# A change to a kernel

A Trainium2 kernel in raw Bass. Each change is traced through the code before it is run; then its result is given, and at the end why.

## The inputs

From the reference program:

~~~python
D_MODEL = 1024
BATCH = 1
SEQ = 512
DEPTH = 1
CHUNK = 64
HEAD_DIM = 64
A_HEADS = 4
IDX_HEADS = 4
IDX_DIM = 64
TOPK_MAX = 256
A_QBLOCK = 64
B_HEADS = 4
B_PREV_CHUNKS = 8
B_REL_PAST = 256
B_REL_FUTURE = CHUNK - 1
B_REL_SIZE = B_REL_PAST + B_REL_FUTURE + 1
C_HEADS = 4
C_KV_HEADS = 2
WINDOW = 128
C_PREV_CHUNKS = WINDOW // CHUNK - 1
D_HEADS = 4
SB_QBLOCK = 128
T5_BUCKETS = 32
T5_MAX_DIST = 128
T5_HEADS = A_HEADS + C_HEADS
N_BRANCH = 4
BRANCH_WIDTH = 4 * HEAD_DIM
D_FF = -(-(8 * D_MODEL) // (3 * 256)) * 256
ALPHA = (2 * DEPTH) ** 0.25
BETA = (8 * DEPTH) ** -0.25
LN_EPS = 1e-5
NEG_INF = -1e30
IN_WIDTH = sum(IN_SIZES)
kernel_name = 'hybrid_chunk_streaming_block'
_drawn_inputs = setup_inputs
def setup_inputs(seed: int = 0) -> dict:
    key = jax.random.key(seed)
    ks = jax.random.split(key, 14)
    def nrm(k, shape, scale):
        return jax.random.normal(k, shape, jnp.float32) * scale
    return {
        'x': nrm(ks[0], (BATCH, SEQ, D_MODEL), 1.0),
        'w_in': nrm(ks[1], (DEPTH, D_MODEL, IN_WIDTH), D_MODEL ** -0.5),
        'rel_bias_b': nrm(ks[2], (DEPTH, B_REL_SIZE, B_HEADS), 0.5),
        'sinks_c': nrm(ks[3], (DEPTH, C_HEADS), 1.0),
        'w_branch': nrm(ks[4], (DEPTH, N_BRANCH, BRANCH_WIDTH, D_MODEL), BETA * BRANCH_WIDTH ** -0.5),
        'w_out': nrm(ks[5], (DEPTH, D_MODEL, D_MODEL), BETA * D_MODEL ** -0.5),
        'ln_mix_g': 1.0 + nrm(ks[6], (DEPTH, D_MODEL), 0.02),
        'ln_mix_b': nrm(ks[7], (DEPTH, D_MODEL), 0.02),
        'w_ffn_in': nrm(ks[8], (DEPTH, D_MODEL, 2 * D_FF), D_MODEL ** -0.5),
        'w_ffn_out': nrm(ks[9], (DEPTH, D_FF, D_MODEL), BETA * D_FF ** -0.5),
        'ln_ffn_g': 1.0 + nrm(ks[10], (DEPTH, D_MODEL), 0.02),
        'ln_ffn_b': nrm(ks[11], (DEPTH, D_MODEL), 0.02),
        't5_table': nrm(ks[12], (T5_BUCKETS, T5_HEADS), 0.5),
    }
def setup_inputs(seed=0):
    import zlib
    import numpy as np
    out = dict(_drawn_inputs(seed))
    spreads = {}
    factors = {'rel_bias_b': 5.977,
     'sinks_c': 22.656,
     'ln_mix_b': 2.751,
     'ln_ffn_g': 8.556,
     'ln_ffn_b': 8.278,
     't5_table': 3.354}
    for name, (base, spread) in spreads.items():
        noise = np.random.default_rng([zlib.crc32(name.encode()), seed]).standard_normal(out[name].shape)
        drawn = base * np.exp(spread * noise) if base else spread * noise
        out[name] = jnp.asarray(drawn.astype(out[name].dtype))
    for name, factor in factors.items():
        out[name] = (out[name] * factor).astype(out[name].dtype)
    return out
~~~

## The kernel

This version passes the check below. Parts that the changes do not touch are left out, as marked.

~~~python
from contextlib import ExitStack
import concourse.bass as bass
from concourse import mybir
SEQ, D_MODEL = 512, 1024
P = 128
HEAD = 64
HEADS = 4
D_FF = 2816
ALPHA = 2.0 ** 0.25
LN_EPS = 1e-5
TOPK = 128
NEG = -1e30
TAKEN = -3e38
SCALE = HEAD ** -0.5
UNSCALE = 1.0 / SCALE
T5_HALF, T5_EXACT = 16, 8
REL_PAST, REL_FUTURE = 256, 63
CHUNK_LEN = 64
KT = D_MODEL // P
TOK = SEQ // P
CHUNK_COLS = 2048
CW = CHUNK_COLS // KT
FT = D_FF // P
PAIRS = D_FF // CW
# ... lines 25 to 37 left out
VALUE_PIECES = [(0, 1), (1, 2), (2, 4), (4, KT)]
# ... lines 39 to 41 left out
FOUT0 = FIN0 + 2 * PAIRS
N_CHUNKS = FOUT0 + FT // 2
INDEX_SLOT = 3
UNITS = ([("I", h, INDEX_SLOT + h // 2) for h in range(4)] + [("D", h, 6 + 2 * h) for h in range(4)]
# ... lines 46 to 106 left out
def layer_program(nc, stream, xT, x, t5T, relR, sinks, g1c, b1c, g1, b1, g2, b2, out):
    f32, f32r, bf16 = mybir.dt.float32, mybir.dt.float32r, mybir.dt.bfloat16
    ACT, ALU, AX = mybir.ActivationFunctionType, mybir.AluOpType, mybir.AxisListType
    K = 1024
    base = -(-nc.sbuf_base // 32) * 32
    def at(name, offset, shape, dt):
        return nc.alloc_sbuf_tensor_at(name, shape, dt, offset=base + int(offset))
    x_hi = at("x_hi", 0, [P, KT, SEQ], f32r)
    x_lo = at("x_lo", 16 * K, [P, KT, SEQ], f32r)
    raw = at("raw", 32 * K, [P, 2, CHUNK_COLS], f32)
    w_hi = at("w_hi", 48 * K, [P, 2, CHUNK_COLS], f32r)
    w_lo = at("w_lo", 64 * K, [P, 2, CHUNK_COLS], f32r)
    R = 80 * K
# ... lines 120 to 128 left out
    bias = {"A": at("bias_a", R + 53 * K, [P, HEADS, 512], f32),
# ... lines 130 to 148 left out
    resid = at("resid", R + 88 * K, [P, TOK, D_MODEL], f32)
# ... lines 150 to 155 left out
    ln_g = at("ln_g", R + 104 * K, [P, D_MODEL], f32)
    ln_b = at("ln_b", R + 108 * K, [P, D_MODEL], f32)
    swi = at("swi", R + 112 * K, [P, 2, SEQ], f32)
    result = at("result", 32 * K, [P, TOK, D_MODEL], f32)
# ... lines 160 to 168 left out
    for kinds, even_first, odd in (("ID", R + 36 * K, R + 98 * K), ("B", R + 36 * K, R + 22 * K),
                                   ("CA", R + 8 * K, R + 10 * K)):
        for kind in kinds:
            for parity, where in enumerate(((even_first, top, top + 2 * K), (odd, odd + 2 * K, odd + 4 * K))):
# ... lines 173 to 180 left out
    def tiny(name, i, shape):
        return at(name, small + 32 * i, shape, f32)
    sink_bc = tiny("sink_bc", 0, [P, HEADS])
    row_max = tiny("row_max", 1, [P, TOK])
    neg_max = tiny("neg_max", 2, [P, TOK])
    row_sum = tiny("row_sum", 3, [P, TOK])
    row_inv = tiny("row_inv", 4, [P, TOK])
    sink_exp = tiny("sink_exp", 5, [P, TOK])
    top8 = tiny("top8", 6, [P, 8])
    g1_col = tiny("g1_col", 7, [P, KT])
    b1_col = tiny("b1_col", 8, [P, KT])
    sums = tiny("sums", 9, [P, 2, TOK])
    neg_mean = tiny("neg_mean", 10, [P, TOK])
    squares = tiny("squares", 11, [P, TOK])
    deviation = at("deviation", R + 112 * K, [P, 2, D_MODEL], f32)
    var_eps = tiny("var_eps", 18, [P, TOK])
    rstd = tiny("rstd", 19, [P, TOK])
# ... lines 198 to 203 stand in the diff
    with ctx:
        banks = [ctx.enter_context(nc.psum_tensor(f"bank{i}", [P, 512], f32)) for i in range(8)]
        prod, score, obank = banks[0:4], banks[4:7], banks[7]
        def sem(name):
            return ctx.enter_context(nc.semaphore(name))
        raw_loaded = [sem("raw_loaded_even"), sem("raw_loaded_odd")]
        first_loaded = [sem(f"first_loaded{i}") for i in range(len(PIECES))]
        first_hi_ready, first_lo_ready = sem("first_hi_ready"), sem("first_lo_ready")
        begin_hi_ready, begin_values_ready = sem("begin_hi_ready"), sem("begin_values_ready")
        values_loaded = [sem(f"values_loaded{i}") for i in range(len(VALUE_PIECES))]
        values_hi_ready, values_lo_ready = sem("values_hi_ready"), sem("values_lo_ready")
        small_turned, cvw_ready = sem("small_turned"), sem("cvw_ready")
        x_loaded = [sem(f"x_loaded{i}") for i in range(len(PIECES))]
        sink_loaded, resid_loaded = sem("sink_loaded"), sem("resid_loaded")
        ln1_loaded, ln2_loaded, cols_loaded = sem("ln1_loaded"), sem("ln2_loaded"), sem("cols_loaded")
        tables_loaded, vec_stored, bias_loaded = sem("tables_loaded"), sem("vec_stored"), sem("bias_loaded")
        stored = sem("stored")
        pool_step, consts_ready, bias_ready = sem("pool_step"), sem("consts_ready"), sem("bias_ready")
        x_hi_ready, x_lo_ready = sem("x_hi_ready"), sem("x_lo_ready")
        hi_ready, lo_ready = sem("hi_ready"), sem("lo_ready")
        out_chunk_done, ffn_chunk_done, merged = sem("out_chunk_done"), sem("ffn_chunk_done"), sem("merged")
        tile_done, act_emptied, dve_emptied = sem("tile_done"), sem("act_emptied"), sem("dve_emptied")
        scores_done, stage2_done, pv_done = sem("scores_done"), sem("stage2_done"), sem("pv_done")
        relu_ready, index_used = sem("relu_ready"), sem("index_used")
        logits_ready, exp_ready, probs_ready = sem("logits_ready"), sem("exp_ready"), sem("probs_ready")
        abs_ready, soft_ready, log_ready, stick_ready = sem("abs_ready"), sem("soft_ready"), sem("log_ready"), sem("stick_ready")
        stack_hi_ready, stack_lo_ready, warm_ready = sem("stack_hi_ready"), sem("stack_lo_ready"), sem("warm_ready")
        probsT_ready, o_hi_ready, o_lo_ready = sem("probsT_ready"), sem("o_hi_ready"), sem("o_lo_ready")
        pT_hi_ready, v_hi_ready, v_lo_ready = sem("pT_hi_ready"), sem("v_hi_ready"), sem("v_lo_ready")
        o_part_ready, o_sum_ready = sem("o_part_ready"), sem("o_sum_ready")
        act_step, dve_step = sem("act_step"), sem("dve_step")
        y_hi_ready, y_lo_ready = sem("y_hi_ready"), sem("y_lo_ready")
        mix_done, mean_ready, squares_ready = sem("mix_done"), sem("mean_ready"), sem("squares_ready")
        var_ready, root_ready = sem("var_ready"), sem("root_ready")
        rstd_ready, norm_ready = sem("rstd_ready"), sem("norm_ready")
        turned, x1t_ready = sem("turned"), sem("x1t_ready")
        x1_hi_ready, x1_lo_ready, x1_scaled = sem("x1_hi_ready"), sem("x1_lo_ready"), sem("x1_scaled")
        gate_done, up_done = sem("gate_done"), sem("up_done")
# ... lines 242 to 247 stand in the diff
            if kind == "C":
                return t[:, h % 2], t[:, 2], HEAD * (h // 2)
            if kind == "I":
                return t[:, h // 2], t[:, 2], HEAD * (h % 2)
            return t[:, h // 2], t[:, 2 + h // 2], HEAD * (h % 2)
        def stack_rows(kind, h):
            row = head_rows(kind, h)[2]
            return slice(row, row + HEAD), slice(HEAD - row, 2 * HEAD - row)
        def new_keys(kind, h):
# ... lines 257 to 262 left out
        def bias_keys(kind, h, width):
            return bias[kind][:, h, 0:width][:, ::-1]
# ... lines 265 to 273 left out
        def wait_used(eng, c):
            if c < OUT0:
                eng.wait_ge(tile_done, TILE0[c + 1])
            elif c < FIN0 - 1:
                eng.wait_ge(out_chunk_done, c - OUT0 + 1)
            elif c == FIN0 - 1:
                eng.wait_ge(mix_done, 2 * TOK)
            elif c < FOUT0:
                eng.wait_ge((gate_done, up_done)[(c - FIN0) % 2], 2 * ((c - FIN0) // 2 + 1))
            else:
                eng.wait_ge(ffn_chunk_done, c - FOUT0 + 1)
        def load_values(eng, i):
            k, end = VALUE_PIECES[i]
            eng.dma_start(by_tile(raw, 0)[:, k:end, 0:CVW],
                          stream[0].rearrange("p (k n) -> p k n", k=KT)[:, k:end, 0:CVW]).then_inc(values_loaded[i], 16)
        def values_of(w, i):
            k, end = VALUE_PIECES[i]
            return by_tile(w, 0)[:, k:end, 0:P]
        @block.sync
        def _(sp):
            sp.dma_start(xraw[:, 0:1, :], xT[:, 0:1, :]).then_inc(x_loaded[0], 16)
            for i, (k, end) in enumerate(PIECES):
                s = slice(CW * k, CW * end)
                if i and k in VALUES_AT:
                    load_values(sp, VALUES_AT[k])
                sp.dma_start(raw[:, 1, s], stream[1, :, s]).then_inc(first_loaded[i], 16)
                if i:
                    sp.dma_start(xraw[:, k:end, :], xT[:, k:end, :]).then_inc(x_loaded[i], 16)
            sp.dma_start(early_raw[:], stream[2]).then_inc(raw_loaded[0], 16)
            sp.wait_ge(lo_ready, 1)
            sp.dma_start(raw[:, 1, :], stream[3]).then_inc(raw_loaded[1], 16)
            with sp.Fori(4, N_CHUNKS - 1, 2) as c:
                for j in range(2):
                    sp.wait_ge(lo_ready, c - 2 + j)
                    sp.dma_start(raw[:, j, :], stream[bass.ds(c + j, 1)].rearrange("a p n -> p (a n)")).then_inc(raw_loaded[j], 16)
            for tok in range(TOK - 1):
                sp.wait_ge(out_ready, tok + 1)
                sp.dma_start(out[tok * P:(tok + 1) * P, :], result[:, tok, :]).then_inc(stored, 16)
            sp.wait_ge(out_ready, TOK)
            sp.dma_start(out[P * (TOK - 1):, 0:512], result[:, TOK - 1, 0:512]).then_inc(stored, 16)
            sp.wait_ge(stored, 16 * (TOK + 1))
        @block.gpsimd
        def _(pool):
            steps = [0]
            def step(ins):
                steps[0] += 1
                ins.then_inc(pool_step, 1)
            def step_wait():
                pool.wait_ge(pool_step, steps[0])
# ... lines 323 to 328 stand in the diff
                pool.affine_select(out=m[:], in_=m[:], compare_op=ALU.not_equal, fill=1.0, base=0,
                                   pattern=[[-1, P]], channel_multiplier=1)
            pool.affine_select(out=not_causal[:], in_=not_causal[:], compare_op=ALU.is_gt, fill=NEG, base=0,
                               pattern=[[1, P]], channel_multiplier=-1).then_inc(consts_ready, 1)
            pool.wait_ge(x_loaded[-1], 16)
            pool.wait_ge(raw_loaded[0], 16)
            pool.dma_start(t5_sb[:], t5T).then_inc(tables_loaded, 16)
            pool.dma_start(rel_sb[:], relR).then_inc(tables_loaded, 16)
            pool.dma_start(sink_bc[:], bass.AP(sinks.tensor, sinks.offset, [[0, P], [1, HEADS]])).then_inc(sink_loaded, 16)
            pool.dma_start(g1_col[:], g1c).then_inc(cols_loaded, 16)
# ... lines 339 to 341 left out
            for a, b, bucket in t5_ranges(lo, P):
                first, end = VL - (b - lo), VL - (a - lo)
                step(pool.tensor_scalar(vec_t5[:, first:end], t5_sb[:, bucket:bucket + 1].to_broadcast([2 * HEADS, b - a]),
                                              UNSCALE, 1.0, ALU.mult, ALU.mult))
            n_rel = REL_PAST + REL_FUTURE + 1
            after = VL - (-REL_PAST - lo + n_rel)
            for a, b, src in ((0, after, rel_sb[:, n_rel - 1:n_rel].to_broadcast([HEADS, after])),
                              (after, after + n_rel, rel_sb[:, ::-1]),
                              (after + n_rel, VL, rel_sb[:, 0:1].to_broadcast([HEADS, VL - after - n_rel]))):
                step(pool.tensor_scalar(vec_rel[:, a:b], src, UNSCALE, 1.0, ALU.mult, ALU.mult))
            step_wait()
# ... lines 353 to 355 left out
            for tile, row, width in ((bias["B"], 2 * HEADS, 512), (bias["C"], HEADS, 256), (bias["A"], 0, 512)):
                first = vec_dram.offset + row * VL + 1
                pool.dma_start(tile[:], bass.AP(vec_dram.tensor, first, [[1, P], [VL, HEADS], [1, width]])).then_inc(bias_loaded, 16)
            pool.wait_ge(bias_loaded, 16 * 3)
            for t in ("A", "B"):
                pool.memset(bias[t][0:CHUNK_LEN, :, 0:CHUNK_LEN], NEG * UNSCALE)
            pool.memset(bias["C"][0:CHUNK_LEN, :, 0:CHUNK_LEN], NEG * UNSCALE)
            pool.memset(bias["C"][0:CHUNK_LEN, :, 256 - CHUNK_LEN:256], NEG * UNSCALE)
            pool.memset(bias["C"][CHUNK_LEN:P, :, 256 - 2 * CHUNK_LEN:256], NEG * UNSCALE).then_inc(bias_ready, 1)
            pool.wait_ge(merged, 8 * (len(BRANCH_ORDER) - 1))
            pool.dma_start(resid[:], x.rearrange("(t p) n -> p t n", p=P)).then_inc(resid_loaded, 16)
            wait_used(pool, N_SLOTS - 1)
# ... lines 368 to 386 stand in the diff
            def step(ins):
                steps[0] += 1
                ins.then_inc(act_step, 1)
            def step_wait():
                act.wait_ge(act_step, steps[0])
            def high(c):
                s = c % 2
                act.wait_ge(raw_loaded[s], 16 * (c // 2))
                if c >= 2:
                    wait_used(act, c - 2)
                act.activation(w_hi[:, s, :], raw[:, s, :], ACT.Copy).then_inc(hi_ready, 1)
            def empty_tile(c, j):
# ... lines 399 to 402 left out
                if kind == "G":
                    branch, quarter = what
                    if what == SLOTS[-1][1]:
                        act.activation(probs[:, 512 * j:512 * (j + 1)], src[:], ACT.Tanh, scale=0.5).then_inc(act_emptied, 1)
# ... lines 407 to 412 left out
                    ins = act.activation(gates[:, 2 * quarter + j, :], src[:], ACT.Tanh, scale=0.5)
                elif kind == "W":
                    ins = act.activation(gates[:, j, :], src[:], ACT.Copy)
# ... lines 416 to 426 left out
            def y_high(k):
                act.wait_ge(merged, 8 * (len(BRANCH_ORDER) - 2) + k + 1)
                act.activation(y_hi[:, k, :], y[:, k, :], ACT.Copy, scale=0.5).then_inc(y_hi_ready, 1)
            def index_relu(n):
                h = UNITS[n][1]
                for b, r in enumerate((3, 2, 1)):
# ... lines 433 to 436 left out
                    act.activation(probs[:, b * 512 + col:b * 512 + col + width], score[b][:, col:col + width],
                                   ACT.Relu, scale=SCALE * 0.5).then_inc(relu_ready, 1)
            def stick_log(n):
                act.wait_ge(pv_done, pv_before(n))
                for b in range(3):
                    w = bank_width("D", b)
                    act.wait_ge(scores_done, score_banks_before(n) + b + 1)
                    act.activation(probsT[:, b * 512:b * 512 + w], score[b][:, 0:w], ACT.Abs, scale=SCALE).then_inc(abs_ready, 1)
# ... lines 445 to 452 left out
            def stick_weights(n):
                for b in range(3):
                    s = slice(b * 512, b * 512 + bank_width("D", b))
                    act.wait_ge(log_ready, 3 * d_before(n) + b + 1)
                    last = act.activation(probs[:, s], probs[:, s], ACT.Exp)
                last.then_inc(stick_ready, 1)
            def softmax_exp(n):
                kind, h, _ = UNITS[n]
                act.wait_ge(logits_ready, soft_before(n) + 1)
                for r in (3, 2, 0, 1):
                    b, col, _, width = score_place(kind, r)
                    s = slice(b * 512 + col, b * 512 + col + width)
                    last = act.activation(probs[:, s], probs[:, s], ACT.Exp, bias=neg_max[:, r:r + 1],
                                          accum_out=row_sum[:, r:r + 1])
                if kind == "C":
                    last = act.activation(sink_exp[:], neg_max[:], ACT.Exp, bias=sink_bc[:, h:h + 1])
# ... lines 469 to 501 left out
            def stack_high(n):
# ... lines 503 to 513 left out
                last = act.activation(q_stack[rows, :], q[rows, :], ACT.Copy)
                if new_keys(kind, h):
                    act.activation(k_stack[rows, :], k[rows, :], ACT.Copy)
                    last = act.activation(k_stack[others, :], k[rows, :], ACT.Copy)
# ... lines 518 to 592 left out
            def norm(tok, width=D_MODEL):
                act.wait_ge(rstd_ready, tok + 1)
                v = resid[:, tok, 0:width]
                act.activation(v, v, ACT.Identity, scale=rstd[:, tok:tok + 1], bias=shift[:, tok:tok + 1]).then_inc(norm_ready, 1)
            def square(n, tok):
                act.wait_ge(mean_ready, TOK * n + tok + 1)
                if TOK * n + tok >= 2:
                    act.wait_ge(squares_ready, TOK * n + tok - 1)
                act.activation(deviation[:, tok % 2, :], resid[:, tok, :], ACT.Square, bias=neg_mean[:, tok:tok + 1],
                               accum_out=squares[:, tok:tok + 1]).then_inc(squares_ready, 1)
            def x1_high(half, first, end):
                for k in range(first, end):
                    act.wait_ge(x1t_ready, KT * half + k + 1)
                    act.activation(x_hi[:, k, HALF[half]], x1t[:, k, HALF[half]], ACT.Copy).then_inc(x1_hi_ready, 1)
# ... lines 607 to 616 left out
            norm(3, D_MODEL // 2)
            def high_of(c, s, loads, used, count):
                act.wait_ge(raw_loaded[s], loads * 16)
                act.wait_ge(used, count)
                act.activation(w_hi[:, s, :], raw[:, s, :], ACT.Copy).then_inc(hi_ready, 1)
            def ffn_pair(p, parity, first=False, early=False):
# ... lines 623 to 625 left out
                else:
                    high_of(FIN0 + 1 + 2 * p, (FIN0 + 1) % 2, p + (FIN0 + 1) // 2, up_done, 2 * p)
                for j in range(2):
                    act.wait_ge(gate_done, 2 * p + (j + 1))
                    if not first:
                        act.wait_ge(h_lo_ready, 2 * p + (j - 1))
                    act.activation(swi[:, j, :], banks[4 * parity + j][:], ACT.Tanh, scale=0.5).then_inc(tanh_ready, 1)
                high_of(FIN0 + 2 + 2 * p, FIN0 % 2, p + (FIN0 + 2) // 2, gate_done, 2 * p + 2)
                for j in range(2):
# ... lines 635 to 644 stand in the diff
        def _(dve):
            steps = [0]
            def step(ins):
                steps[0] += 1
                ins.then_inc(dve_step, 1)
            def step_wait():
                dve.wait_ge(dve_step, steps[0])
            def low(c, s=None):
                s = c % 2 if s is None else s
                dve.wait_ge(hi_ready, c)
                dve.tensor_tensor(w_lo[:, s, :], raw[:, s, :], w_hi[:, s, :].bitcast(f32), ALU.subtract).then_inc(lo_ready, 1)
            def gate_product(i, c, d):
                dve.wait_ge(tile_done, TILE0[c] + d + 1)
                dve.scalar_tensor_tensor((gates if i else y)[:, d, :], gates[:, d, :], 1.0, prod[(TILE0[c] + d) % 4][:],
                                         ALU.add, ALU.mult).then_inc(dve_emptied, 1)
            def add_branch(i, d):
                dve.wait_ge(dve_emptied, 8 * i + d + 1)
                dve.tensor_tensor(y[:, d, :], y[:, d, :], gates[:, d, :], ALU.add).then_inc(merged, 1)
            def late_gate(d):
                j = d - EARLY
                dve.wait_ge(act_emptied, emptied_before("act", TILE0[N_SLOTS - 1]) + j + 1)
                step(dve.scalar_tensor_tensor(gates[:, d, :], probs[:, 512 * j:512 * (j + 1)], 1.0, gates[:, d, :],
                                              ALU.add, ALU.mult))
                step_wait()
                dve.tensor_tensor(y[:, d, :], y[:, d, :], gates[:, d, :], ALU.add).then_inc(merged, 1)
            def y_low(k):
                dve.wait_ge(y_hi_ready, k + 1)
                dve.scalar_tensor_tensor(y_lo[:, k, :], y[:, k, :], 0.5, y_hi[:, k, :].bitcast(f32), ALU.mult,
                                         ALU.subtract).then_inc(y_lo_ready, 1)
            def stack_low(n):
# ... lines 675 to 684 left out
                last = dve.tensor_tensor(q_stack[others, :], q[rows, :], q_stack[rows, :].bitcast(f32), ALU.subtract)
                if new_keys(kind, h):
                    for part in (rows, others) if kind == "I" else (rows,):
                        last = dve.tensor_tensor(k_low[part, :], k[rows, :], k_stack[rows, :].bitcast(f32), ALU.subtract)
                last.then_inc(stack_lo_ready, 1)
            def index_unit(n):
                h = UNITS[n][1]
                dve.wait_ge(cvw_ready, 1)
                for b, r in enumerate((3, 2, 1)):
# ... lines 694 to 699 left out
                    else:
                        dve.wait_ge(index_used, 3 * (h - 1) + b + 1)
                        ins = dve.scalar_tensor_tensor(sel[:, s], probs[:, s], weight, sel[:, s], ALU.mult, ALU.add)
                    ins.then_inc(index_used, 1)
                if h == HEADS - 1:
                    dve.wait_ge(index_used, 3 * HEADS)
                    for b, r in enumerate((3, 2, 1)):
                        end = b * 512 + P * (r + 1)
                        last = dve.memset(sel[0:CHUNK_LEN, end - CHUNK_LEN:end], NEG)
# ... lines 709 to 747 left out
            def mask_unit(n):
                dve.wait_ge(bias_ready, 1)
                dve.wait_ge(stage2_done, stage2_banks_before(n))
                for r in (3, 2, 1):
                    b, col, _, width = score_place("A", r)
                    s = slice(b * 512 + col, b * 512 + col + width)
                    last = dve.tensor_tensor(probs[:, s], bias_keys("A", UNITS[n][1], width), sel[:, s], ALU.add)
                step(last)
                step_wait()
            def softmax_unit(n, before, t):
# ... lines 758 to 762 left out
                for r in ((0, 1, 2, 3) if kind == "C" else (3, 2, 0, 1)):
# ... lines 764 to 768 left out
                    last = dve.tensor_tensor_reduce(out=probs[:, s], in0=score[b][:, col:col + width], in1=added, scale=SCALE,
# ... lines 770 to 782 left out
                for r in (3, 2, 0, 1):
                    b, col, _, width = score_place(kind, r)
                    s = slice(b * 512 + col, b * 512 + col + width)
                    last = dve.tensor_scalar(probs[:, s], probs[:, s], row_inv[:, r:r + 1], None, ALU.mult)
# ... lines 787 to 837 left out
            for t in range(1, N_SLOTS):
# ... lines 839 to 901 left out
                if t == MASK_SLOT:
                    for b, r in enumerate((3, 2, 1)):
                        s = slice(b * 512, b * 512 + P * (r + 1))
                        last = dve.tensor_scalar(sel[:, s], sel[:, s], TAKEN / 2, NEG * UNSCALE, ALU.is_gt, ALU.mult)
                    step(last)
                    step_wait()
# ... lines 908 to 913 left out
                low(c + 1)
            def row_means(done, tok):
                for half in range(2):
                    dve.wait_ge(done, 2 * tok + half + 1)
                    v = resid[:, tok, 512 * half:512 * (half + 1)]
                    step(dve.scalar_tensor_tensor(v, v, ALPHA, banks[2 * tok + half][:], ALU.mult, ALU.add,
                                                  accum_out=sums[:, half, tok:tok + 1]))
                step_wait()
                dve.tensor_scalar(neg_mean[:, tok:tok + 1], sums[:, 0, tok:tok + 1], sums[:, 1, tok:tok + 1], -1.0 / D_MODEL,
# ... lines 923 to 938 stand in the diff
            def x1_turned(half):
                for k in range(KT):
                    dve.wait_ge(turned, 4 * half + k // 2 + 1)
                    first = SEQ // 2 * (k % 2)
                    dve.tensor_scalar(x1t[:, k, HALF[half]], banks[4 * half + k // 2][:, first:first + SEQ // 2], g1_col[:, k:k + 1],
                                      b1_col[:, k:k + 1], ALU.mult, ALU.add).then_inc(x1t_ready, 1)
            def x1_low(half, first, end):
                for k in range(first, end):
                    dve.wait_ge(x1_hi_ready, KT * half + k + 1)
                    dve.tensor_tensor(x_lo[:, k, HALF[half]], x1t[:, k, HALF[half]], x_hi[:, k, HALF[half]].bitcast(f32),
                                      ALU.subtract).then_inc(x1_lo_ready, 1)
            row_means(mix_done, 0)
            row_means(mix_done, 1)
            refine(0, 0)
            refine(0, 1)
            row_means(mix_done, 2)
            dve.wait_ge(cols_loaded, 32)
            x1_turned(0)
            refine(0, 2)
            x1_low(0, 0, KT // 2)
            row_means(mix_done, 3)
            low(FIN0)
            x1_low(0, KT // 2, KT)
            refine(0, TOK - 1)
            dve.wait_ge(rstd_ready, TOK)
            v = resid[:, TOK - 1, D_MODEL // 2:]
            dve.tensor_scalar(v, v, rstd[:, TOK - 1:TOK], shift[:, TOK - 1:TOK], ALU.mult, ALU.add).then_inc(norm_half_ready, 1)
            def ffn_pair(p, parity, first=False, early=False):
# ... lines 967 to 970 left out
                for j in range(2):
                    dve.wait_ge(tanh_ready, 2 * p + (j + 1))
                    dve.scalar_tensor_tensor(swi[:, j, :], swi[:, j, :], 1.0, banks[4 * parity + j][:], ALU.add,
                                             ALU.mult).then_inc(gated, 1)
# ... lines 975 to 978 left out
                for j in range(2):
                    dve.wait_ge(up_done, 2 * p + (j + 1))
                    dve.wait_ge(gated, 2 * p + (j + 1))
                    dve.scalar_tensor_tensor(swi[:, j, :], swi[:, j, :], 0.5, banks[4 * parity + 2 + j][:], ALU.mult,
                                             ALU.mult).then_inc(hidden_ready, 1)
                for j in range(2):
                    dve.wait_ge(h_hi_ready, 2 * p + (j + 1))
                    dve.tensor_tensor(h_lo[:, bass.ds(2 * p + j, 1), :], swi[:, j:j + 1, :],
                                      h_hi[:, bass.ds(2 * p + j, 1), :].bitcast(f32), ALU.subtract).then_inc(h_lo_ready, 1)
            def scale_rows(tok):
                if tok == 0:
                    dve.wait_ge(turned, KT)
                    dve.wait_ge(ln1_loaded, 32)
                step(dve.tensor_tensor(resid[:, tok, :], resid[:, tok, :], ln_g[:], ALU.mult))
# ... lines 993 to 1026 stand in the diff
            WARM_UP = 7
            PAUSE = 9
            def products(dst, lhs, rhs, k_tiles, between=None, pause=0, lo_chunk=None):
                n_all = len(PARTS) * len(k_tiles)
                for n, (a, b, k) in enumerate((a, b, k) for a, b in PARTS for k in k_tiles):
                    if n == pause and between is not None:
                        between()
                    if lo_chunk is not None and n == 2 * len(k_tiles):
                        pe.wait_ge(lo_ready, lo_chunk)
                    ins = pe.matmul(dst, lhs[a](k), rhs[b](k), start=n == 0, stop=n == n_all - 1)
                return ins
            def columns(s, first, width, stride):
                if s is None:
                    return [lambda k, w=w: w[:, stride * k + first:stride * k + first + width] for w in (early_hi, early_lo)]
                return [lambda k, w=w: w[:, s, stride * k + first:stride * k + first + width] for w in (w_hi, w_lo)]
# ... lines 1042 to 1046 left out
            def first_chunks():
                tiles = [columns(0, 0, P, CW), columns(1, 0, P, CW), columns(1, P, P, CW)]
                for i, (first, end) in enumerate(PIECES):
                    v = sum(k <= first for k, _ in VALUE_PIECES)
                    pe.wait_ge(x_hi_ready, i + 1)
                    for n, (a, b) in enumerate(((0, 0), (1, 0), (0, 1))):
                        if n == 2:
                            pe.wait_ge(x_lo_ready, i + 1)
                        for g, w in enumerate(tiles):
# ... lines 1056 to 1069 left out
                            if g == 1 and n == 1:
                                if end == KT:
                                    pe.wait_ge(lo_ready, 1)
# ... lines 1073 to 1079 left out
            def turn_small():
                pe.wait_ge(consts_ready, 1)
# ... lines 1082 to 1112 left out
            def unit_scores(n):
# ... lines 1114 to 1124 left out
                order = {"I": ((3,), (2,), (1,)), "C": ((0, 1), (2, 3))}.get(kind, ((3,), (2, 0), (1,)))
# ... lines 1126 to 1137 left out
            def unit_stage2(n):
                kind, h, _ = UNITS[n]
                order = ((0, 1), (2, 3)) if kind == "C" else ((0,), (1, 3), (2,))
# ... lines 1141 to 1144 left out
                for bank_keys in order:
                    for kb in bank_keys:
                        b, col, q0, width = key_place(kind, kb)
                        for r in range(q0 // P, (q0 + width) // P):
                            pb, pcol, k0, _ = score_place(kind, r)
                            p0 = pb * 512 + pcol + P * kb - k0
                            c0 = col + P * r - q0
# ... lines 1152 to 1171 left out
            for t in range(2, N_SLOTS):
# ... lines 1173 to 1175 left out
                pe.wait_ge(hi_ready if t == 2 else lo_ready, t)
                def units():
                    if now is not None:
                        unit_scores(now)
                    if before is not None:
                        unit_values(before)
                if t in (INDEX_SLOT, INDEX_SLOT + 1):
                    for half in range(2):
                        slot_half(t, half, lambda: unit_scores(2 * (t - INDEX_SLOT) + half))
# ... lines 1185 to 1194 left out
            def turn(half):
                for tok in (2 * half, 2 * half + 1):
                    pe.wait_ge(norm_ready, tok + 1)
                    if half:
                        pe.wait_ge(mean_ready, TOK)
                    for k in range(KT):
                        if tok == TOK - 1 and k == KT // 2:
                            pe.wait_ge(norm_half_ready, 1)
                        first = SEQ // 2 * (k % 2) + P * (tok % 2)
# ... lines 1204 to 1209 stand in the diff
                    return pe.matmul(banks[2 * tok + half][:], left[a][:, k, P * tok:P * (tok + 1)],
                                     (w_hi, w_lo)[b][:, (c0 + j) % 2, first:first + 512], start=k == 0 and n == 0,
                                     stop=k == 2 * n_chunks - 1 and n == len(PARTS) - 1)
                for j in range(n_chunks - 2):
                    pe.wait_ge(lo_ready, c0 + j)
                    for kk in range(2):
                        pe.wait_ge(left_ready, 2 * j + kk + 1)
                        for tok in (2, 3, 0, 1):
                            if j == 0 and kk == 0 and tok == 0:
                                first_banks_free()
                            for n in range(len(PARTS)):
# ... lines 1221 to 1232 stand in the diff
                            for n in range(len(PARTS)):
                                ins = tile(j, tok, kk, n, half)
                        if j == n_chunks - 1:
                            ins.then_inc(done, 1)
                    if j == n_chunks - 2 and tok == TOK - 1:
                        ins.then_inc(chunk_signal, 1)
            pe.wait_ge(dve_emptied, EMPTIED_BY.count("dve"))
            pe.wait_ge(probsT_ready, stage2_banks_before(len(UNITS)))
            pe.wait_ge(o_lo_ready, HEADS * len(BRANCH_ORDER))
            rows_product(OUT0, KT // 2, (y_hi, y_lo), out_chunk_done, mix_done, y_lo_ready,
                         lambda: pe.wait_ge(act_emptied, EMPTIED_BY.count("act")), lambda: turn(0))
            def x1_tiles(which, half):
# ... lines 1245 to 1248 left out
                for n, (a, b, k) in enumerate(steps):
                    pe.wait_ge(x1_lo_ready if b else x1_hi_ready, KT * half + k + 1)
                    if n == 0:
                        pe.wait_ge(hi_ready, FIN0 + which)
                    if n == KT + KT // 2:
                        pe.wait_ge(lo_ready, FIN0 + which)
                    for j in range(2):
                        if n == 0 and half == 0:
                            pe.wait_ge(x1t_ready, 2 * (2 * which + j + 1))
                        ins = pe.matmul(banks[2 * which + j][:, HALF[half]], w[j][a](k), (x_hi, x_lo)[b][:, k, HALF[half]],
                                        start=n == 0, stop=n == len(steps) - 1)
                        if half and n == len(steps) - 1:
                            ins.then_inc((gate_done, up_done)[which], 1)
            def ffn_pair(p, parity, first=False, early=False):
# ... lines 1263 to 1269 left out
                for which, signal, freed in ((0, gate_done, gated), (1, up_done, hidden_ready)):
                    pe.wait_ge(lo_ready, 2 * p + (FIN0 + which))
# ... lines 1272 to 1336 left out
~~~

## The check

Each version is built for the chip and then run in the instruction-level simulator with its race detector on. The run must end, and the outputs must be finite and agree with the reference within bounds. A version can fail by a data race, a semaphore race, a deadlock, NaN or inf, wrong values, a read of memory that it has not written, or a refusal by the build. The simulator fills memory that was never written with NaN and refuses most reads of bytes that still belong to an earlier tile. The race detector takes semaphore waits and drains, with what follows from them, as order. Queue order serves between TensorE's matmuls and transposes, except in the row-tile case below; on another engine it does not order a compute instruction's write after an earlier compute instruction's read, whatever the distance. It also counts as data races, when nothing orders them, two engines on one PSUM bank and 32-partition quadrant, reads included; two matmuls from different row tiles of one tiling mode into one bank and quadrant; and two Pool instructions in which different Q7 cores both read or both write the same 16 partitions, the cores being counted from each operand's start partition. A wait on an engine's compute instruction covers its earlier compute instructions. Most reads of SBUF or PSUM bytes last written under another tensor's name are refused, padding included.

## Change 1, to the kernel above

~~~diff
--- before.py
+++ after.py
@@ -198,6 +198,12 @@
     newton = tiny("newton", 20, [P, TOK])
     shift = tiny("shift", 21, [P, TOK])
     minus_half = tiny("minus_half", 22, [P, 1])
+    eps_col = tiny("eps_col", 12, [P, 1])
+    log_var = tiny("log_var", 13, [P, TOK])
+    part_mean = tiny("part_mean", 14, [P, 1])
+    offset = tiny("offset", 15, [P, 2])
+    part_squares = tiny("part_squares", 16, [P, 2])
+    rest_var = tiny("rest_var", 17, [P, 1])
     VL = SEQ + P
     vec_dram = nc.dram_tensor("bias_vectors", (3 * HEADS, VL), f32, kind="Internal").ap()
     ctx = ExitStack()
@@ -242,6 +248,10 @@
         tanh_ready, gated, hidden_ready, h_hi_ready, h_lo_ready = (
             sem("tanh_ready"), sem("gated"), sem("hidden_ready"), sem("h_hi_ready"), sem("h_lo_ready"))
         ffn_done, out_ready, norm_half_ready = sem("ffn_done"), sem("out_ready"), sem("norm_half_ready")
+        center_ready, gain_ready = sem("center_ready"), sem("gain_ready")
+        end_hi_ready, end_lo_ready = sem("end_hi_ready"), sem("end_lo_ready")
+        part_mean_ready, end_sum_ready = sem("part_mean_ready"), sem("end_sum_ready")
+        part_squares_ready, rest_var_ready = sem("part_squares_ready"), sem("rest_var_ready")
         block = ctx.enter_context(nc.Block())
         def head_rows(kind, h):
             t = qk[kind]
@@ -323,6 +333,7 @@
             pool.memset(ident[:], 0.0)
             pool.memset(ident_bf[:], 0.0)
             pool.memset(not_causal[:], 0.0)
+            pool.memset(eps_col[:], LN_EPS)
             step(pool.memset(minus_half[:], -0.5))
             step_wait()
             for m in (ident, ident_bf):
@@ -368,19 +379,27 @@
             pool.dma_start(ln_g[:], bass.AP(g1.tensor, g1.offset, [[0, P], [1, D_MODEL]])).then_inc(ln1_loaded, 16)
             pool.dma_start(ln_b[:], bass.AP(b1.tensor, b1.offset, [[0, P], [1, D_MODEL]])).then_inc(ln1_loaded, 16)
             pool.wait_ge(ln1_loaded, 32)
-            def root(n, tok):
-                pool.wait_ge(squares_ready, TOK * n + tok + 1)
+            def root(tok):
+                pool.wait_ge(squares_ready, tok + 1)
                 pool.tensor_scalar(var_eps[:, tok:tok + 1], squares[:, tok:tok + 1], 1.0 / D_MODEL, LN_EPS, ALU.mult,
                                    ALU.add).then_inc(var_ready, 1)
-                pool.wait_ge(var_ready, TOK * n + tok + 1)
+                pool.wait_ge(var_ready, tok + 1)
                 pool.tensor_tensor(rstd[:, tok:tok + 1], var_eps[:, tok:tok + 1], minus_half[:], ALU.pow).then_inc(root_ready, 1)
             for tok in range(TOK):
-                root(0, tok)
+                root(tok)
             pool.wait_ge(x1_scaled, TOK)
             pool.dma_start(ln_g[:], bass.AP(g2.tensor, g2.offset, [[0, P], [1, D_MODEL]])).then_inc(ln2_loaded, 16)
             pool.dma_start(ln_b[:], bass.AP(b2.tensor, b2.offset, [[0, P], [1, D_MODEL]])).then_inc(ln2_loaded, 16)
-            for tok in range(TOK):
-                root(1, tok)
+            pool.wait_ge(ln2_loaded, 32)
+            pool.tensor_scalar(ln_g[:], ln_g[:], -0.5, 1.0, ALU.mult, ALU.mult).then_inc(gain_ready, 1)
+            pool.wait_ge(gain_ready, 1)
+            end = slice(D_MODEL // 2, D_MODEL)
+            pool.wait_ge(end_sum_ready, 1)
+            pool.wait_ge(mean_ready, 2 * TOK)
+            step(pool.tensor_tensor(result[:, TOK - 1, end], resid[:, TOK - 1, end],
+                                    neg_mean[:, TOK - 1:TOK].to_broadcast([P, D_MODEL // 2]), ALU.add))
+            step_wait()
+            pool.tensor_tensor(result[:, TOK - 1, end], result[:, TOK - 1, end], ln_g[:, end], ALU.mult).then_inc(center_ready, 1)
         @block.scalar
         def _(act):
             steps = [0]
@@ -635,10 +654,34 @@
                     act.wait_ge(hidden_ready, 2 * p + (j + 1))
                     act.activation(h_hi[:, bass.ds(2 * p + j, 1), :], swi[:, j:j + 1, :], ACT.Copy).then_inc(h_hi_ready, 1)
             ffn_pairs(act, ffn_pair)
-            for c in range(FOUT0, N_CHUNKS - 1):
+            act.preload_act_table_set("natural_log_exp_and_others")
+            for c in range(FOUT0, N_CHUNKS - 2):
                 high(c + 1)
-            for tok in range(TOK):
+            end = (N_CHUNKS - 1) % 2
+            act.wait_ge(raw_loaded[end], 16 * ((N_CHUNKS - 1) // 2))
+            wait_used(act, N_CHUNKS - 3)
+            for kk in range(2):
+                s = slice(D_MODEL * kk, D_MODEL * (kk + 1))
+                act.activation(w_hi[:, end, s], raw[:, end, s], ACT.Copy).then_inc(end_hi_ready, 1)
+            def root(tok, squares, rest):
+                one = slice(tok, tok + 1)
+                step(act.activation(log_var[:, one], squares, ACT.Ln, scale=1.0 / D_MODEL, bias=rest))
+                step_wait()
+                act.activation(rstd[:, one], log_var[:, one], ACT.Exp, scale=-0.5).then_inc(root_ready, 1)
+            act.wait_ge(consts_ready, 1)
+            for tok in range(TOK - 1):
                 square(1, tok)
+                act.wait_ge(squares_ready, TOK + tok + 1)
+                root(tok, squares[:, tok:tok + 1], eps_col[:])
+            act.wait_ge(squares_ready, 2 * TOK - 1)
+            for half, ready in enumerate((part_mean_ready, end_sum_ready)):
+                s = slice(512 * half, 512 * (half + 1))
+                act.wait_ge(ready, 1)
+                act.activation(deviation[:, half, s], resid[:, TOK - 1, s], ACT.Square, bias=part_mean[:],
+                               accum_out=part_squares[:, half:half + 1]).then_inc(part_squares_ready, 1)
+            act.wait_ge(rest_var_ready, 1)
+            act.wait_ge(part_squares_ready, 2)
+            root(TOK - 1, part_squares[:, 1:2], rest_var[:])
             act.wait_ge(out_ready, TOK + 1)
             act.dma_start(out[P * (TOK - 1):, 512:], result[:, TOK - 1, 512:]).then_inc(stored, 16)
         @block.vector
@@ -923,16 +966,25 @@
                                   ALU.add, ALU.mult).then_inc(mean_ready, 1)
             def refine(n, tok):
                 one = slice(tok, tok + 1)
+                if n:
+                    last = tok == TOK - 1
+                    if last:
+                        dve.wait_ge(part_squares_ready, 2)
+                    else:
+                        dve.wait_ge(squares_ready, TOK + tok + 1)
+                    step(dve.tensor_scalar(var_eps[:, one], part_squares[:, 1:2] if last else squares[:, one], 1.0 / D_MODEL,
+                                           rest_var[:] if last else LN_EPS, ALU.mult, ALU.add))
+                    step_wait()
                 dve.wait_ge(root_ready, TOK * n + tok + 1)
                 step(dve.scalar_tensor_tensor(newton[:, one], rstd[:, one], var_eps[:, one], rstd[:, one], ALU.mult, ALU.mult))
                 step_wait()
+                if n:
+                    dve.scalar_tensor_tensor(rstd[:, one], newton[:, one], -3.0, rstd[:, one], ALU.add,
+                                             ALU.mult).then_inc(rstd_ready, 1)
+                    return
                 step(dve.tensor_scalar(newton[:, one], newton[:, one], -0.5, 1.5, ALU.mult, ALU.add))
                 step_wait()
-                ins = dve.tensor_tensor(rstd[:, one], rstd[:, one], newton[:, one], ALU.mult)
-                if n:
-                    ins.then_inc(rstd_ready, 1)
-                    return
-                step(ins)
+                step(dve.tensor_tensor(rstd[:, one], rstd[:, one], newton[:, one], ALU.mult))
                 step_wait()
                 dve.tensor_tensor(shift[:, one], neg_mean[:, one], rstd[:, one], ALU.mult).then_inc(rstd_ready, 1)
             dve.wait_ge(resid_loaded, 16)
@@ -993,34 +1045,58 @@
                 step_wait()
                 dve.tensor_tensor(resid[:, tok, :], resid[:, tok, :], ln_b[:], ALU.add).then_inc(x1_scaled, 1)
             ffn_pairs(dve, ffn_pair)
-            for c in range(FOUT0, N_CHUNKS - 1):
+            for c in range(FOUT0, N_CHUNKS - 2):
                 low(c + 1)
-            def center(tok):
+            end = (N_CHUNKS - 1) % 2
+            for kk in range(2):
+                s = slice(D_MODEL * kk, D_MODEL * (kk + 1))
+                dve.wait_ge(end_hi_ready, kk + 1)
+                dve.tensor_tensor(w_lo[:, end, s], raw[:, end, s], w_hi[:, end, s].bitcast(f32), ALU.subtract).then_inc(end_lo_ready, 1)
+            def center(tok, s=slice(0, D_MODEL)):
                 dve.wait_ge(mean_ready, TOK + tok + 1)
-                step(dve.scalar_tensor_tensor(result[:, tok, :], resid[:, tok, :], neg_mean[:, tok:tok + 1], ln_g[:],
+                step(dve.scalar_tensor_tensor(result[:, tok, s], resid[:, tok, s], neg_mean[:, tok:tok + 1], ln_g[:, s],
                                               ALU.add, ALU.mult))
-            def finish(tok, halves):
+            def finish(tok, s=slice(0, D_MODEL)):
                 dve.wait_ge(rstd_ready, TOK + tok + 1)
                 step_wait()
-                for i in range(halves):
-                    s = slice(D_MODEL // halves * i, D_MODEL // halves * (i + 1))
-                    dve.scalar_tensor_tensor(result[:, tok, s], result[:, tok, s], rstd[:, tok:tok + 1], ln_b[:, s],
-                                             ALU.mult, ALU.add).then_inc(out_ready, 1)
+                dve.scalar_tensor_tensor(result[:, tok, s], result[:, tok, s], rstd[:, tok:tok + 1], ln_b[:, s],
+                                         ALU.mult, ALU.add).then_inc(out_ready, 1)
+            def end_sum(half):
+                dve.wait_ge(ffn_done, 2 * (TOK - 1) + half + 1)
+                v = resid[:, TOK - 1, 512 * half:512 * (half + 1)]
+                return dve.scalar_tensor_tensor(v, v, ALPHA, banks[2 * (TOK - 1) + half][:], ALU.mult, ALU.add,
+                                                accum_out=sums[:, half, TOK - 1:TOK])
             dve.wait_ge(x1_scaled, TOK)
-            dve.wait_ge(ln2_loaded, 32)
-            dve.wait_ge(lo_ready, N_CHUNKS - 1)
-            row_means(ffn_done, 0)
-            center(0)
-            row_means(ffn_done, 1)
-            center(1)
-            for tok in range(2):
-                refine(1, tok)
-                finish(tok, 1)
-            for tok in range(2, TOK):
+            dve.wait_ge(gain_ready, 1)
+            dve.wait_ge(end_lo_ready, 2)
+            for tok in range(TOK - 1):
                 row_means(ffn_done, tok)
                 center(tok)
                 refine(1, tok)
-                finish(tok, 2 if tok == TOK - 1 else 1)
+                finish(tok)
+            last = slice(TOK - 1, TOK)
+            step(end_sum(0))
+            step_wait()
+            dve.tensor_scalar(part_mean[:], sums[:, 0, last], -2.0 / D_MODEL, None, ALU.mult).then_inc(part_mean_ready, 1)
+            end_sum(1).then_inc(end_sum_ready, 1)
+            dve.wait_ge(end_sum_ready, 1)
+            dve.wait_ge(part_mean_ready, 1)
+            dve.tensor_scalar(neg_mean[:, last], sums[:, 0, last], sums[:, 1, last], -1.0 / D_MODEL,
+                              ALU.add, ALU.mult).then_inc(mean_ready, 1)
+            dve.wait_ge(mean_ready, 2 * TOK)
+            step(dve.tensor_tensor(offset[:, 0:1], neg_mean[:, last], part_mean[:], ALU.subtract))
+            step_wait()
+            step(dve.scalar_tensor_tensor(offset[:, 1:2], offset[:, 0:1], -1.0, offset[:, 0:1], ALU.mult, ALU.mult))
+            dve.wait_ge(part_squares_ready, 1)
+            step(dve.tensor_scalar(part_squares[:, 0:1], part_squares[:, 0:1], 1.0 / D_MODEL, LN_EPS, ALU.mult, ALU.add))
+            step_wait()
+            dve.tensor_tensor(rest_var[:], part_squares[:, 0:1], offset[:, 1:2], ALU.add).then_inc(rest_var_ready, 1)
+            dve.wait_ge(rest_var_ready, 1)
+            center(TOK - 1, slice(0, 512))
+            refine(1, TOK - 1)
+            finish(TOK - 1, slice(0, 512))
+            dve.wait_ge(center_ready, 1)
+            finish(TOK - 1, slice(512, D_MODEL))
         @block.tensor
         def _(pe):
             PARTS = ((0, 0), (0, 1), (1, 0))
@@ -1204,6 +1280,26 @@
                         ins = pe.transpose(banks[4 * half + k // 2][:, first:first + P], resid[:, tok, P * k:P * (k + 1)], ident[:])
                         if tok % 2 and k % 2:
                             ins.then_inc(turned, 1)
+            def last_chunks_by_tokens(tile, c0, n_chunks, chunk_signal, done, left_ready):
+                pe.wait_ge(lo_ready, c0 + n_chunks - 2)
+                pe.wait_ge(left_ready, 2 * n_chunks)
+                for tok in range(TOK):
+                    for half in range(2):
+                        for kk in range(2):
+                            for n in range(len(PARTS)):
+                                ins = tile(n_chunks - 2, tok, kk, n, half)
+                    if tok == TOK - 1:
+                        ins.then_inc(chunk_signal, 1)
+                    order = [(half, kk) for half in range(2) for kk in range(2)]
+                    if tok == 0:
+                        order = [(half, kk) for kk in range(2) for half in range(2)]
+                    for half, kk in order:
+                        if tok == 0 and half == 0:
+                            pe.wait_ge(end_lo_ready, kk + 1)
+                        for n in range(len(PARTS)):
+                            ins = tile(n_chunks - 1, tok, kk, n, half)
+                        if kk:
+                            ins.then_inc(done, 1)
             def rows_product(c0, n_chunks, left, chunk_signal, done, left_ready, first_banks_free, before_last=None):
                 def tile(j, tok, kk, n, half):
                     (a, b), k, first = PARTS[n], 2 * j + kk, D_MODEL * kk + 512 * half
@@ -1221,12 +1317,15 @@
                                 for half in range(2):
                                     ins = tile(j, tok, kk, n, half)
                     ins.then_inc(chunk_signal, 1)
+                if before_last is None:
+                    last_chunks_by_tokens(tile, c0, n_chunks, chunk_signal, done, left_ready)
+                    return
                 for j, tok in [(0, 0), (0, 1), (1, 0), (1, 1), (0, 2), (1, 2), (0, 3), (1, 3)]:
                     j += n_chunks - 2
                     if tok == 0:
                         pe.wait_ge(lo_ready, c0 + j)
                         pe.wait_ge(left_ready, 2 * j + 2)
-                    if before_last is not None and j == n_chunks - 2 and tok == TOK - 1:
+                    if j == n_chunks - 2 and tok == TOK - 1:
                         before_last()
                     for half in range(2):
                         for kk in range(2):
~~~

### Trace

1. Hunks in the diff's order.
- `tiny` slots 12 to 17: `eps_col`, `log_var`, `part_mean`, `offset`, `part_squares`, `rest_var`.
- Eight new semaphores.
- Pool: `eps_col` memset.
- Pool: phase-1 `root` removed, `ln_g` scaled by -0.5, and the second half of `result` row tile 3 centred there.
- ACT: table preload, last chunk copied in two halves (`end_hi_ready`), phase-1 root through Ln and Exp, split squares for tile 3.
- DVE `refine`: computes `var_eps` itself in phase 1 and ends with factor -2.
- DVE tail: last chunk low in halves (`end_lo_ready`), partial mean, offset, `rest_var`, `finish` by slice.
- PE: `last_chunks_by_tokens` orders the last two chunks of the FFN output by token tile.

2. Space. Slots are 32 bytes apart. The largest new one is `log_var`, [P, 4] f32 = 16 bytes. Printed slots stop at 11 and resume at 18, so 12 to 17 collide with no printed `tiny`. `deviation` sits at `R + 112 * K`, outside this strip. Closed by `squares = tiny("squares", 11` and `var_eps = tiny("var_eps", 18`.

3. `eps_col`. Is its memset ordered before the ACT read, having no increment? ACT does `act.wait_ge(consts_ready, 1)`, raised by the later Pool `affine_select` on `not_causal`. A wait on that instruction covers earlier Pool ones.

4. Chunk counts. FT = 22, so the output has 11 chunks and N_CHUNKS = FOUT0 + 11. `sp.Fori(4, N_CHUNKS - 1, 2)` loads pairs (c, c+1), with c even, so the last chunk is odd and `end` = 1. ACT `high` runs for FOUT0+1 to N_CHUNKS-2; the last chunk uses the same two waits that `high(N_CHUNKS-1)` would. `wait_used(act, N_CHUNKS - 3)` needs `ffn_chunk_done` >= 9, and `for j in range(n_chunks - 2)` gives 9. No cycle.

5. Does anything still want `lo_ready` = N_CHUNKS-1? SP's largest wait is c-2+j = N_CHUNKS-3. PE now waits `c0 + n_chunks - 2` = N_CHUNKS-2, reached by DVE's last `low`. The old DVE wait for N_CHUNKS-1 is replaced by `end_lo_ready` 2. Closed.

6. Halves. kk = 0 covers columns 0:1024 and kk = 1 covers 1024:2048; `tile` reads from `D_MODEL * kk + 512 * half`, 512 wide. Tile 0 goes (half, kk) = (0,0), (1,0), (0,1), (1,1), waiting `end_lo_ready` 1 then 2 at half 0. Every later read follows the 2. The DVE write of `w_lo` slot 1 follows `end_hi_ready`, which follows ACT's wait on PE for chunk N_CHUNKS-3, so no WAR is open.

7. Accumulation groups. In bank 2*tok+half, chunk 9 gives k = 18, 19 and chunk 10 gives k = 20, 21. `stop` needs k == 21 and n == 2, the final product. `done` is raised at kk = 1: bank 0, bank 1, then 2, 3, up to 7, matching `2 * tok + half + 1`. After bank 6 is signalled only bank 7 is written, so DVE's `end_sum(0)` does not collide. For tile 0, bank 0 is signalled after its last write and bank 1 follows. `left_ready` of 22 equals two per pair over 11 pairs. `chunk_signal` attaches to an instruction of chunk 9, `done` to ones of chunk 10. The FFN call of `rows_product` is left out; the new default path is taken where `before_last` is None.

8. `result` over `raw`. Both occupy 32K to 48K. Could `center(0)` overwrite `raw` while read? DVE waits `end_lo_ready` 2, which covers its earlier lows, and it had waited `end_hi_ready` 2, which covers ACT's earlier copies. Pool's write to tile 3 waits `end_sum_ready`, issued after that. Closed.

9. `ln_g` and `ln_b`. Pool waits `x1_scaled` TOK, loads both, waits `ln2_loaded` 32, scales `ln_g`, raises `gain_ready`. DVE's removed wait on `ln2_loaded` follows from `gain_ready`. Pool also waits for its own scaling before reading `ln_g`.

10. Phase-1 root for tiles 0 to 2. `squares_ready` is 4 after phase 0, then 5, 6, 7. ACT and DVE both wait TOK+tok+1 before reading `squares`. `log_var` is read after `step_wait`. `root_ready` is 4 from Pool, 5 to 8 from ACT. Could different engines meet one wait? DVE's phase-0 refinement waited for Pool's four, and ACT's phase-1 `mean_ready` depends on that DVE work, so the increments are ordered. `var_eps` is rewritten by DVE after the phase-0 root waits, which cover Pool's reads. ACT's write of `rstd` follows the old norm reads through the PE and DVE chain.

11. Arithmetic. `newton` = r*v*r, then (newton - 3)*r = -2 times the Newton result. `ln_g` carries -0.5, so the product is the normalised value times g. Tile 3's second half uses the same scaled `ln_g` on Pool, and both halves call `finish` with `ln_b` unscaled. Closed.

12. Tile 3 variance. `part_mean` = -2*sum0/1024 = -m0, the first half's mean. Squares around m0 sum to D*var + D*(m-m0)^2. `offset` 0 = m0 - m, `offset` 1 = its negative square, and `rest_var` = ps0/D + eps - (m0-m)^2. Adding ps1/D gives var + eps. ACT forms it through Ln scale and bias, DVE through `var_eps`. Equal.

13. Tile 3 ordering. `end_sum(0)` is stepped and waited before `part_mean`. ACT's half 0 waits `part_mean_ready`, which covers the `resid` write; half 1 waits `end_sum_ready`. DVE rewrites `part_squares[:, 0:1]` after count 1 while ACT may write column 1: different bytes. ACT reads column 1 after 2. The mean waits for both sums. `offset[:, 1:2]` and the column-0 rewrite share the following `step_wait`. `rest_var` is read after `rest_var_ready`.

14. `deviation` WAW: half 0 hits [0, 0:512], last written by square(1,2); half 1 hits [1, 512:1024], by square(1,1). `act.wait_ge(squares_ready, 2 * TOK - 1)` = 7 covers both.

15. Pool centring. `end_sum_ready` covers `resid`, and `mean_ready` 8 = 4+3+1 covers `neg_mean`. Operands are SBUF, with no PSUM. The in-place multiply follows `step_wait`, and DVE finishes after `center_ready`. DVE's own half is 0:512, disjoint.

16. Outputs. `out_ready` goes 1, 2, 3, 4 (first half), 5 (second half). SP waits 1 to 4, ACT waits 5. `stored` totals 5*16 = 80, the value SP wants.

17. Operands. `tensor_scalar` with an immediate first and [P, 1] second is a pointer scalar plus a constant, both allowed for the Vector engine. As the Trainium skill's ScalarE: Activation LUTs page has it, one set holds both exp and ln, and cheap functions are in every set. The preload helper's behaviour is not visible; its set name matches.

18. Weighing. No order, count or formula failed. The riskiest new access is `result` tile 3 written by Pool over `raw`, closed by `pool.wait_ge(end_sum_ready, 1)` behind DVE's `end_lo_ready` wait. Remaining doubt lies in the unseen call and the preload helper. The forecast is a pass.

Verdict before the run: it passes the check (chance of passing: 84 in 100).

### Result

The version passed the check. It also gave the right result on a Trainium2 chip.

## Why change 1 passed

A near version deadlocked:

~~~text
DeadlockException: Deadlock detected!
simulate(): machine quiescent with 42 timeline(s) still parked — deadlock:
  core 0 I-1345: parked on SemWait { wait: SyncWait { sync_type: semaphore, id: 101, ant_name: Some("raw_loaded_odd"), wait_mode: sem_ge_imm, wait_value: Some(560), wait_reg: None }, receive_overhead_ns: 4 }
  core 0 I-198: parked on SemWait { wait: SyncWait { sync_type: semaphore, id: 197, ant_name: Some("out_ready"), wait_mode: sem_ge_imm, wait_value: Some(1), wait_reg: None }, receive_overhead_ns: 0 }
[cut]
~~~

From that version to this one:

~~~diff
--- before.py
+++ after.py
@@ -659,5 +659,5 @@
                 high(c + 1)
             end = (N_CHUNKS - 1) % 2
-            act.wait_ge(raw_loaded[end], 16 * (N_CHUNKS // 2))
+            act.wait_ge(raw_loaded[end], 16 * ((N_CHUNKS - 1) // 2))
             wait_used(act, N_CHUNKS - 3)
             for kk in range(2):
~~~

The easiest place to break was the last chunk's copy, taken out of `high(c)` and written by hand. Its wait must ask for no more than the loads that SP makes into that half of `raw`. The odd semaphore gets one increment of 16 from `stream[3]` and one per trip of `sp.Fori(4, N_CHUNKS - 1, 2)`. The near version's 560 is 16 * 35 on `raw_loaded_odd`, so `N_CHUNKS` is 70. The loop makes 33 trips, c = 4 to 68, and the odd total is 34 loads, or 544. Chunk 1 goes to `first_loaded` instead.

`16 * ((N_CHUNKS - 1) // 2)` is 16 * 34 = 544, which `high(69)` would also have asked for. The near version's `16 * (N_CHUNKS // 2)` asks for a load that never comes. ACT then never raises `end_hi_ready`, DVE never raises `end_lo_ready`, PE stops before the last chunk's products, and `out_ready` stays at 0. That fits the message's second line, a wait for `out_ready` at 1, likely SP's first store. The rule comes from the code: a wait value must not exceed all the increments that its semaphore receives. The passing version also ran right on the chip.

The trace in hindsight. Step 4 decided it: it matched the hand-written waits to those of `high(N_CHUNKS-1)`. It showed the parity, but never added up the odd loads, 1 + 33 = 34, against the 544 awaited. Step 2's claim that `deviation` lies "outside this strip" rests on the value of `small`, which is left out. Step 7 took the FFN call from left-out lines, and step 17 left the preload helper open. The pass and the right result on the chip settle these doubts for this kernel: the build accepted the preload call, and the outputs agreed.

To carry over. When the last trip of a double-buffered loop is peeled out by hand, recompute each wait from the chunk's own index and add up the loads that its buffer's semaphore really receives, leaving out chunks signalled elsewhere.
